# A change to a kernel

A Trainium2 kernel in raw Bass. Each change is traced through the code before it is run; then its result is given, and at the end why.

## The inputs

From the reference program:

~~~python
D_MODEL = 1024
BATCH = 1
SEQ = 256
DEPTH = 1
N_MEM = 256
A_HEADS = 8
A_HEAD_DIM = 64
A_WIDTH = A_HEADS * A_HEAD_DIM
IDX_HEADS = 8
IDX_DIM = 64
TOPK_MAX = 256
Q_BLOCK = 128
CONV_WIDTH = 512
CONV_K = 3
X_HEADS = 4
X_HEAD_DIM = D_MODEL // X_HEADS
D_FF = 2816
ROPE_THETA = 10000.0
EPS = 1e-6
SPLITS = (A_WIDTH, A_HEAD_DIM, A_HEAD_DIM, IDX_HEADS * IDX_DIM, IDX_DIM, IDX_HEADS,
          CONV_WIDTH, CONV_WIDTH, CONV_WIDTH, D_MODEL, D_MODEL)
IN_WIDTH = (A_WIDTH + 2 * A_HEAD_DIM + IDX_HEADS * IDX_DIM + IDX_DIM + IDX_HEADS
            + 3 * CONV_WIDTH + 2 * D_MODEL)
DEPTH_2 = 2
N_A_LAYERS = DEPTH_2 // 2
N_B_LAYERS = DEPTH_2 - N_A_LAYERS
HEAD_DIM = 64
RWKV_HEADS = D_MODEL // HEAD_DIM
D_DECAY_LORA = max(32, int(round(1.8 * D_MODEL ** 0.5 / 32)) * 32)
D_AAA_LORA = max(32, int(round(1.8 * D_MODEL ** 0.5 / 32)) * 32)
D_MV_LORA = max(32, int(round(1.3 * D_MODEL ** 0.5 / 32)) * 32)
GN_EPS = 64e-5
N_Q_HEADS = D_MODEL // HEAD_DIM
def setup_inputs(seed=0):
    out = dict(first_inputs(seed))
    for name, value in second_inputs(seed + 1).items():
        if name != "x":
            out[name + "_2"] = value
    return out
def setup_inputs(seed=0):
    import zlib
    import numpy as np
    out = dict(_drawn_inputs(seed))
    spreads = {}
    factors = {'ffn2_post_g': 3.524,
     'ln_mix_2': 4.888,
     'ln_mlp_2': 3.497,
     'a_w1_2': 8.0,
     'a_w2_2': 8.0,
     'a_a1_2': 4.767,
     'a_a2_2': 4.774,
     'a_gn_g_2': 30.122,
     'a_gn_b_2': 31.937,
     'kv_norm_2': 8.0,
     'k_gain_2': 8.0,
     'b_q_gain_2': 8.0,
     'b_sinks_2': 200.0}
    for name, (base, spread) in spreads.items():
        noise = np.random.default_rng([zlib.crc32(name.encode()), seed]).standard_normal(out[name].shape)
        drawn = base * np.exp(spread * noise) if base else spread * noise
        out[name] = __import__('jax').numpy.asarray(drawn.astype(out[name].dtype))
    for name, factor in factors.items():
        out[name] = (out[name] * factor).astype(out[name].dtype)
    return out
~~~

## The kernel

This version passes the check below. Parts that the changes do not touch are left out, as marked.

~~~python
from contextlib import ExitStack
import numpy as np
import concourse.bass as bass
from concourse import mybir
F32 = mybir.dt.float32
F32R = mybir.dt.float32r
U8 = mybir.dt.uint8
ALU = mybir.AluOpType
ACT = mybir.ActivationFunctionType
AX = mybir.AxisListType.X
P = 128
SEQ = 256
# ... lines 13 to 17 left out
HD = 64
# ... lines 19 to 32 left out
DECAY = float(np.exp(-0.5))
# ... lines 34 to 46 left out
for _n, _w in (("ident", 128), ("cos", 64), ("sin", 64), ("causal", 384), ("invalid", 384), ("dist", 384), ("tri", 129),
               ("ends", 2), ("upper", 512), ("pair", 128), ("ident64", 64)):
# ... lines 49 to 51 left out
LEVELS = 5
HALF = P // 2
def shape_constants():
    c = np.zeros((P, N_CONST), np.float32)
    def put(name, a):
        at, w = CONSTS[name]
        c[:, at:at + w] = a.reshape(P, w)
    i = np.arange(P)
    eye = np.eye(P, dtype=np.float32)
    put("ident", eye)
    inv = np.float32(10000.0) ** (-np.arange(0, HD, 2, dtype=np.float32) / np.float32(HD))
    ang = np.arange(SEQ, dtype=np.float32)[:, None] * inv[None, :]
    put("cos", np.cos(ang).reshape(NT, P, 32).transpose(1, 0, 2).astype(np.float32))
    put("sin", np.sin(ang).reshape(NT, P, 32).transpose(1, 0, 2).astype(np.float32))
    q = np.concatenate([np.repeat(i[:, None], P, 1), np.repeat(i[:, None] + P, SEQ, 1)], 1)
    k = np.concatenate([np.arange(P), np.arange(SEQ)])[None, :]
    put("causal", (k <= q).astype(np.float32))
    put("invalid", np.where(k <= q, 0.0, NONCAUSAL).astype(np.float32))
    dist = q - k
    put("dist", np.where((dist >= 0) & (dist < P), dist, BIG).astype(np.float32))
    s, t = i[:, None], i[None, :]
    before = np.arange(-1, P)[None, :]
# ... lines 74 to 80 stand in the diff
    lev = np.zeros((P, 2, LEVELS + 1, HALF), np.float32)
    for n in range(LEVELS + 1):
        b = 2 ** n
        same = r // (2 * b) == q // (2 * b)
        lev[:, 0, n], lev[:, 1, n] = same & (r // b < q // b), same & (r // b > q // b)
# ... lines 86 to 89 left out
    def one(self, sem=None):
        sem = self.results if sem is None else sem
        if isinstance(sem, Later):
            sem = sem.sem
        self.reached[sem.name] = self.reached.get(sem.name, 0) + 1
        self.last = (sem, self.reached[sem.name])
        return sem, 1
class Later:
    def __init__(self, sem, before):
        self.sem, self.before = sem, before
# ... lines 100 to 107 left out
    def add(self, src, slot=None, parts=None, width=512):
        c = len(self.src)
        slot = self.next if slot is None else slot % SPLIT_SLOTS
# ... lines 111 to 123 left out
def build(nc, a, out):
    with ExitStack() as ctx:
# ... lines 126 to 129 left out
        def sem(name):
            return ctx.enter_context(nc.semaphore(name))
# ... lines 132 to 146 left out
        levels = sb("levels", [P, 2, LEVELS + 1, HALF], U8)
# ... lines 148 to 152 left out
        acc = ps("acc", [P, NT, D])
        gp = ps("gp", [P, NT, 512])
# ... lines 155 to 158 left out
        ident = const("ident")
# ... lines 160 to 186 left out
        def split_hi_one(A, c, loaded, loaded_n, used_n, r, s, parts=None, n=512):
# ... lines 188 to 193 left out
            for n, (j, at, row) in enumerate(parts):
# ... lines 195 to 201 left out
        def split_lo_one(V, c, r, s, parts=None, n=512):
# ... lines 203 to 206 left out
            for n, (j, at, row) in enumerate(parts):
# ... lines 208 to 225 left out
        class Product:
            def __init__(self, w, kts, blocks, gain=None):
                self.blocks, self.kts, self.first = blocks, kts, []
                for c0, n in blocks:
                    self.first.append(len(plan.src))
                    for k in range(0, kts, 2):
                        parts = None if gain is None else [(j, slice(0, n), gain + k + j) for j in range(2)]
# ... lines 233 to 306 left out
        class ToColumns:
            turned, hi, done, done_plain = sem("turned"), sem("cols_hi"), sem("cols_done"), sem("plain_cols_done")
# ... lines 309 to 319 left out
            def pe_token(self, T, t, src, ready):
                T.e.wait_ge(*ready)
                for g in range(2):
# ... lines 323 to 325 left out
                    for k in range(4):
                        mm = T.e.transpose(tp[:, g, k * P:(k + 1) * P], src(t)[:, (4 * g + k) * P:(4 * g + k + 1) * P], ident)
                    mm.then_inc(*T.one(self.turned))
            def act_token(self, A, t, *targets):
                for k in range(self.kts):
                    A.e.wait_ge(self.turned, self.turned0 + 2 * t + k // 4 + 1)
# ... lines 332 to 345 left out
            def pe_wide(self, T, t, g, bank, src, ready):
                T.e.wait_ge(*ready)
                for k in range(4):
                    mm = T.e.transpose(bank[:, k * P:(k + 1) * P], src[:, (4 * g + k) * P:(4 * g + k + 1) * P], ident)
                mm.then_inc(*T.one(self.turned))
            def wide(self, x, t, g):
                return x[:, 4 * g:4 * g + 4, t * P:(t + 1) * P]
            def act_wide(self, A, t, g, bank, x):
                A.e.wait_ge(self.turned, self.turned0 + 2 * t + g + 1)
# ... lines 355 to 363 left out
            def pe_group(self, T, n, src):
                if n >= 2:
                    T.e.wait_ge(*self.done_at(2 * (n - 1)))
                for j in range(2):
                    for t in range(NT):
                        at = (2 * j + t) * P
                        mm = T.e.transpose(tp[:, n % 2, at:at + P], src(2 * n + j, t), ident)
                mm.then_inc(*T.one(self.turned))
# ... lines 372 to 376 left out
            def act_group(self, A, n, x, gain=None):
                A.e.wait_ge(self.turned, self.turned0 + n + 1)
# ... lines 379 to 391 left out
            def act_plain(self, A, x, gain):
                for k in range(self.kts):
                    A.e.wait_ge(self.turned, self.turned0 + k // 2 + 1)
# ... lines 395 to 397 left out
        class PreNorm:
            scaled = sem("norm_scaled")
            def __init__(self, gain, scratch, x, deferred=False, second=None):
                self.rms, self.turn = Rms(), ToColumns(plain=x is None, by_token=deferred, sets=1 if second is None else 2)
                self.gain, self.scratch, self.x, self.deferred = gain, scratch, x, deferred
                self.targets = [(x, gain)] + ([] if second is None else [second])
# ... lines 404 to 486 left out
        class FeedForward:
# ... lines 488 to 569 left out
            def act_middle_token(self, A, i, t):
                if self.gated:
                    A.e.activation(self.silu[:, t, 0:256], gp[:, t, 0:256], ACT.Silu, scale=self.norm.st[:, t:t + 1]).then_inc(self.acted, 1)
                else:
                    A.e.activation(self.silu[:, t, :], gp[:, t, :], ACT.Relu, scale=self.norm.st[:, t:t + 1]).then_inc(self.acted, 1)
# ... lines 575 to 746 left out
            def act_out_token(self, A, t):
                (hi, lo), turned = self.tail_at(t)
                A.e.wait_ge(self.tail_turned, self.tail0 + t + 1)
                A.e.activation(hi, turned, ACT.Copy).then_inc(self.tail_hi, 1)
            def dve_out_token(self, V, t):
                (hi, lo), turned = self.tail_at(t)
                V.e.wait_ge(self.tail_hi, self.tail0 + t + 1)
                V.e.tensor_tensor(lo, turned, hi.bitcast(F32), ALU.subtract).then_inc(self.tail_cols, 1)
# ... lines 755 to 804 left out
        class SetUp:
            def sp(self, sp):
                sp.dma_start(ident, a["consts"][:, 0:P]).then_inc(consts_loaded, 16)
# ... lines 808 to 821 left out
            def sp_rest(self, sp):
                sp.dma_start(consts[:, P:N_CONST], a["consts"][:, P:N_CONST]).then_inc(levels_loaded, 16)
                sp.dma_start(flat(0, 0, 2 * (LEVELS + 1) * HALF), a["levels"]).then_inc(levels_loaded, 16)
            def pe(self, T):
# ... lines 826 to 828 left out
                T.e.transpose(gp[:, 0, 0:n], gain_rows[0][0:n, :], ident[0:n, 0:n]).then_inc(*T.one(gains_turned))
                T.e.transpose(gp[:, 0, n:n + 48], gain_rows[1][0:48, :], ident[0:48, 0:48]).then_inc(*T.one(gains_turned))
            def act(self, A):
                A.e.wait_ge(gains_turned, 2)
                n = GAIN_SPLIT
                A.e.activation(gains[:, 0:n], gp[:, 0, 0:n], ACT.Copy).then_inc(*A.one(gains_ready))
                A.e.activation(gains[:, GAINS["mu"]:GAINS["mu"] + 48], gp[:, 0, n:n + 48], ACT.Copy).then_inc(*A.one(gains_ready))
# ... lines 836 to 839 left out
            def dve_levels(self, V):
                V.e.wait_ge(levels_loaded, 32)
                V.e.tensor_copy(levels[:, :, :, :].rearrange("p a l s -> p (a l s)"), flat(0, 0, 2 * (LEVELS + 1) * HALF)).then_inc(*V.one())
# ... lines 843 to 854 left out
        class Mix:
            BLOCKS = [(512, 512), (1024, 200), (0, 512), (GATE_C, 512), (CONV_IN, 512), (GATE_B, 512),
                      (G_A, 512), (G_A + 512, 512), (G_B, 512), (G_B + 512, 512)]
            def __init__(self):
# ... lines 859 to 868 left out
                self.taken, self.roped, self.turned, self.columns = sem(n + "taken"), sem(n + "roped"), sem(n + "turned"), sem(n + "columns")
# ... lines 870 to 921 left out
            def pe_rows_turn(self, T, bank, slot, at):
# ... lines 923 to 925 left out
                mm.then_inc(*T.one(self.turned))
            def pe_keys_turn(self, T, n, bank, slot, at):
# ... lines 928 to 930 left out
                mm.then_inc(*T.one(self.turned))
# ... lines 932 to 1082 left out
            def act_turned(self, A, n, bank, dst):
                A.e.wait_ge(self.turned, n)
# ... lines 1085 to 1273 left out
            def dve_o_rows(self, V, t):
# ... lines 1275 to 1280 left out
                V.e.tensor_tensor(by_head(self.o_row[t]), by_head(self.side(t)), s.unsqueeze(2).to_broadcast([P, A_HEADS, HD]), ALU.mult).then_inc(*V.one(self.normed))
# ... lines 1282 to 1388 left out
        class MemoryAttention:
            def __init__(self):
# ... lines 1391 to 1398 left out
                self.taken, self.turned, self.columns = Later(mix.taken, 18), Later(mix.turned, 6), Later(mix.columns, 6)
# ... lines 1400 to 1408 left out
            def gp_bank(self, t):
                return gp[:, t, :]
# ... lines 1411 to 1435 left out
            def pe_turn(self, T, n, slot, free):
                T.e.wait_ge(*free)
                for j in range(2):
                    for t in range(NT):
                        k = 2 * (n % 4) + j
                        mm = T.e.transpose(tp[:, n % 2, (2 * j + t) * P:(2 * j + t + 1) * P], rows(slot)[:, t, k * P:(k + 1) * P], ident)
                mm.then_inc(*T.one(self.turned))
            def pe_logits(self, T, n):
                t, g = self.ORDER[n]
                for e in range(2):
                    head = 2 * g + e
                    for j in range(2):
                        mm = T.e.matmul(gp[:, n % 2, e * SEQ:(e + 1) * SEQ], self.q_cols[:, 2 * head + j, t * P:(t + 1) * P],
                                        self.k_cols[:, 2 * head + j, :], start=j == 0, stop=j == 1)
                mm.then_inc(*T.one(self.logit))
            def pe_probs(self, T, head):
# ... lines 1452 to 1454 left out
                for c in range(2):
                    for t in range(NT):
                        mm = T.e.transpose(tp[:, head % 2, (2 * c + t) * P:(2 * c + t + 1) * P], self.probs[:, t, head, c * P:(c + 1) * P], ident)
                mm.then_inc(*T.one(self.p_turned))
            def pe_values(self, T, head):
# ... lines 1460 to 1463 left out
                for j in range(2):
                    for c in range(2):
                        mm = T.e.matmul(gp[:, head % 2, j * SEQ:(j + 1) * SEQ], rows(3)[:, c, head * XHD + j * P:head * XHD + (j + 1) * P],
# ... lines 1467 to 1533 left out
            def act_turn(self, A, n):
                A.e.wait_ge(*stage(self.turned, n + 1))
                x, k = (self.k_cols if n < 4 else self.q_cols), 2 * (n % 4)
                A.e.activation(x[:, k:k + 2, :].rearrange("p k s -> p (k s)"), tp[:, n % 2, :], ACT.Copy).then_inc(*A.one(self.columns))
            def act_exp(self, A, n):
                t, g = self.ORDER[n]
                A.e.wait_ge(*stage(self.maxed, n + 1))
                for e in range(2):
                    head = 2 * g + e
                    at = 4 * t + head
                    A.e.activation(self.probs[:, t, head, :], gp[:, n % 2, e * SEQ:(e + 1) * SEQ], ACT.Exp, scale=XHD ** -0.5,
# ... lines 1545 to 1548 left out
            def act_o(self, A, head):
                A.e.wait_ge(*stage(self.o, head + 1))
                A.e.activation(XA[0][:, 2 * head:2 * head + 2, :].rearrange("p k s -> p (k s)"), gp[:, head % 2, :], ACT.Copy).then_inc(*A.one(self.o_hi))
# ... lines 1552 to 1628 left out
            def dve_max(self, V, n):
# ... lines 1630 to 1632 left out
                V.e.tensor_reduce(m, gp[:, n % 2, :].rearrange("p (h m) -> p h m", h=2), AX, ALU.max, negate=True).then_inc(*V.one())
                V.e.wait_ge(*V.last)
                V.e.tensor_scalar(m, m, XHD ** -0.5, None, ALU.mult).then_inc(*V.one(self.maxed))
            def dve_normed(self, V, n):
# ... lines 1637 to 1641 left out
                V.e.tensor_tensor(p, p, s.unsqueeze(2).to_broadcast([P, 2, SEQ]), ALU.mult).then_inc(*V.one(self.normed))
            def dve_o(self, V, head):
                V.e.wait_ge(*stage(self.o_hi, head + 1))
                at = slice(2 * head, 2 * head + 2)
                hi = XA[0][:, at, :].rearrange("p k s -> p (k s)").bitcast(F32)
                V.e.tensor_tensor(XA[1][:, at, :].rearrange("p k s -> p (k s)"), gp[:, head % 2, :], hi, ALU.subtract).then_inc(*V.one(self.o_done))
# ... lines 1648 to 1692 left out
        class TimeMix:
            R, K, V, W, A, G = range(6)
            GROUPS = R_HEADS // 4
            def __init__(self):
# ... lines 1697 to 1711 left out
                self.prev, self.prev_exp, self.rows_ready, self.turned = sem(n + "prev"), sem(n + "prev_exp"), sem(n + "rows_ready"), sem(n + "turned")
                self.cols, self.pairs, self.masked, self.a_mat = sem(n + "cols"), sem(n + "pairs"), sem(n + "masked"), sem(n + "a_mat")
                self.identity, self.first_x, self.first_y = sem(n + "identity"), sem(n + "first_x"), sem(n + "first_y")
                self.z, self.z_done = [sem(f"{n}z{x}") for x in range(2)], [sem(f"{n}z_done{x}") for x in range(2)]
                self.x, self.x_done = [sem(f"{n}x{x}") for x in range(2)], [sem(f"{n}x_done{x}") for x in range(2)]
                self.inv_y, self.inv_y_done = [sem(f"{n}inv_y{x}") for x in range(2)], [sem(f"{n}inv_y_done{x}") for x in range(2)]
                self.rhs, self.rhs_done, self.u, self.u_done = sem(n + "rhs"), sem(n + "rhs_done"), sem(n + "u"), sem(n + "u_done")
                self.carry, self.carry_done = sem(n + "carry"), sem(n + "carry_done")
                self.y, self.y_done, self.state, self.state_done = sem(n + "y"), sem(n + "y_done"), sem(n + "state"), sem(n + "state_done")
                self.g2_loaded, self.gate, self.centred, self.var = sem(n + "g2_loaded"), sem(n + "gate"), sem(n + "centred"), sem(n + "var")
                self.gn_rstd, self.bonus, self.y_rows, self.squared = sem(n + "gn_rstd"), sem(n + "bonus"), sem(n + "y_rows"), sem(n + "squared")
                self.taken = Later(mix.taken, 30)
                self.h_cols, self.xx, self.xs, self.xs_low = cols(0), cols(1), cols(7), cols(6)
                self.wa = flat(2, 0, 1024).rearrange("p (k n) -> p k n", k=KT)
                self.wa_mu = flat(5, 0, 1024).rearrange("p (k n) -> p k n", k=KT)
# ... lines 1727 to 1741 left out
                self.fm = [[place[:, 1024 * s:1024 * (s + 1)].rearrange("p (j a s) -> p j a s", j=2, a=4) for s in range(2)]
                           for place in (arena[1][:, :], xb[1])]
                self.mt = [place.rearrange("p (m a s) -> p m a s", m=4, a=4) for place in (arena[0][:, :], xb[0])]
                front = mid_f[1]
                self.x_inv = [by_head(flat(3, 0, 256)), by_head(front[:, 0:256])]
                self.y_inv = [by_head(flat(3, 256, 256)), by_head(front[:, 256:512])]
                self.z_buf = [by_head(gain_b[1][:, 512:768]), by_head(front[:, 512:768])]
                self.rhs_buf = [by_head(gain_b[1][:, 0:256]), by_head(flat(3, 1024, 256))]
                self.u_buf = [by_head(gain_b[1][:, 256:512]), by_head(flat(3, 1792, 256))]
# ... lines 1751 to 1802 left out
            def bank(self, q):
                if q == 1:
                    return lambda t: acc[:, t, 0:512]
                return lambda t: (tp if q in (3, 5) else gp)[:, t, :]
# ... lines 1807 to 1810 left out
            def part(self, x, t, g):
# ... lines 1812 to 1814 left out
            def dve_h_cols(self, V, g):
                at = GAINS["ln_mix"] + 4 * g
                V.e.wait_ge(*stage(self.h_turned, g + 1))
                V.e.tensor_tensor(self.part(self.h_cols, 0, g), self.turned_part(g), gains[:, at:at + 4].unsqueeze(2).to_broadcast([P, 4, P]),
# ... lines 1819 to 1826 left out
            def dve_mix_part(self, V, t, g):
                ks, at = slice(4 * g, 4 * g + 4), t * P
# ... lines 1829 to 1840 left out
            def dve_lo_part(self, V, t, g):
                V.e.wait_ge(self.mixed_hi, 2 * t + g + 1)
                V.e.tensor_tensor(self.part(XA[1], t, g), self.part(self.xs, t, g), self.part(XA[0], t, g).bitcast(F32), ALU.subtract).then_inc(*V.one(self.mixed_lo))
            def act_hi_part(self, A, t, g):
                A.e.wait_ge(self.mixed, 2 * t + g + 1)
                A.e.activation(self.part(XA[0], t, g), self.part(self.xs, t, g), ACT.Copy).then_inc(*A.one(self.mixed_hi))
# ... lines 1847 to 1857 left out
            def dve_fold(self, V):
                V.e.wait_ge(self.lora1_loaded, 64)
                for e, n in enumerate((self.W, self.A)):
                    at = GAINS["mu"] + 8 * n
                    V.e.tensor_tensor(self.wa_mu[:, :, 64 * e:64 * e + 64], self.wa[:, :, 64 * e:64 * e + 64],
                                      gains[:, at:at + 8].unsqueeze(2).to_broadcast([P, KT, 64]), ALU.mult).then_inc(*V.one(self.mixed if e else None))
# ... lines 1864 to 1915 left out
            def act_diag(self, A, t):
                A.e.wait_ge(self.pre.rms.ready, NT * self.pre.rms.n + t + 1)
                A.e.activation(self.scaled_ident[:, t, :], ident, ACT.Copy, scale=self.pre.rms.st[:, t:t + 1]).then_inc(*A.one(self.diag))
# ... lines 1919 to 1931 left out
            def pe_r_token(self, T, t, g):
                r = self.prods[0]
                T.e.wait_ge(self.mixed_lo, 2 * t + g + 1)
                for m in range(2 * g, 2 * g + 2):
                    c = r.first[0] + m
                    T.e.wait_ge(lo_done, c + 1)
                    for j in range(2):
                        k = 2 * m + j
                        mm = product(T.e, gp[:, t, :], XA, k, t, plan.split[c], j, 0, 512, k == 0, k == KT - 1)
                    if t == NT - 1:
                        mm.then_inc(chunk_used, 1)
            def pe_wa(self, T):
                T.e.wait_ge(self.lora1_loaded, 64)
                T.e.wait_ge(self.mixed, self.MADE_WA)
                for n, (w, x) in enumerate(((self.wa, self.h_cols), (self.wa_mu, self.xx))):
# ... lines 1947 to 1995 left out
            def pe_rows(self, T):
# ... lines 1997 to 2019 left out
                self.pe_sum(T, 0, lambda b: gp[:, b, :], const("tri")[:, 0:P], self.prev)
# ... lines 2021 to 2023 left out
                self.pe_sum(T, 1, lambda b: gp[:, b, :], const("tri")[:, 0:P], self.prev)
# ... lines 2025 to 2030 left out
            def dve_kk_raw(self, V, b):
# ... lines 2032 to 2034 left out
                V.e.tensor_tensor(self.kk_part(7, b), self.kk_part(5, b), gain_b[1][:, b * 512:(b + 1) * 512].unsqueeze(1).to_broadcast([P, NT, 512]),
# ... lines 2036 to 2042 left out
            def dve_kk_rows(self, V, b):
                V.e.wait_ge(self.kk_rstd, b + 1)
                x = self.by_row_head(self.kk_part(7, b))
                s = self.kk_stat(b).rearrange("p (t h) -> p t h", t=NT).unsqueeze(3).to_broadcast([P, NT, 8, HD])
# ... lines 2047 to 2083 left out
            def pool_rows(self, G):
                for b in range(2):
                    G.e.wait_ge(self.kk_ss, b + 1)
                    s = self.kk_stat(b)
                    G.e.tensor_tensor(s, s, half[:, 0:1].to_broadcast([P, 16]), ALU.pow).then_inc(*G.one(self.kk_rstd))
# ... lines 2089 to 2099 left out
            def act_prev(self, A, t):
                A.e.wait_ge(self.prev, t + 1)
                A.e.activation(rows(0)[:, t, :], gp[:, :, :].rearrange("p b n -> p (b n)"), ACT.Exp).then_inc(*A.one(self.prev_exp))
# ... lines 2103 to 2124 left out
                self.act_decays(A, 1)
                self.take_v_token(A, 0)
                self.act_prev(A, 1)
                A.e.wait_ge(*A.last)
                A.e.activation(self.decay_end, self.decay_end, ACT.Exp).then_inc(*A.one(self.decay_ready))
# ... lines 2130 to 2137 stand in the diff
                at = (4 * g + m) * HD
                return rows(slot)[:, t, at:at + HD]
            def pair_rows(self, slot, t, g, j):
                at = (2 * g + j) * P
                return rows(slot)[:, t, at:at + P]
            def pe_columns(self, T, u):
                s, i, t, g = self.place(u)
                if i:
                    T.e.wait_ge(self.z_done[s], LEVELS * i)
                    T.e.wait_ge(self.rhs_done, u - 1)
                else:
                    T.e.wait_ge(self.prev_exp, NT)
                    T.e.wait_ge(*stage(self.taken, 11 + s))
# ... lines 2151 to 2157 stand in the diff
                s, i, t, g = self.place(u)
                fm = self.fm[i % 2][s]
                T.e.wait_ge(self.cols, 2 * (u + 1))
                if i:
                    T.e.wait_ge(self.y_done, u - 1)
                    T.e.wait_ge(self.state_done, min(u - 1, self.GROUPS))
                for j in range(2):
                    for a in range(2):
                        for e in range(2):
                            part = slice(e * HD, (e + 1) * HD)
                            mm = T.e.matmul(self.stream_banks(s)[2 * j + e][:, 256 * a:256 * a + 256], fm[part, j, 2 + a, :],
                                            fm[part, j, 0:2, :].rearrange("p a s -> p (a s)"), start=True, stop=True)
                            if a:
                                mm.then_inc(*T.one(self.pairs))
            def pe_a_mat(self, T, u):
                s, i, t, g = self.place(u)
# ... lines 2174 to 2183 stand in the diff
                s, i, t, g = self.place(u)
                if n == 0:
                    T.e.wait_ge(self.masked, 4 * u + 4)
# ... lines 2187 to 2194 stand in the diff
                if n == 0:
                    T.e.wait_ge(self.first_y, 2 * (u + 1))
# ... lines 2197 to 2208 stand in the diff
                if t:
                    T.e.wait_ge(self.state_done, u - self.GROUPS + 1)
                for j in range(2):
                    if t:
                        T.e.matmul(tp[:, s, j * P:(j + 1) * P], self.fm[i % 2][s][:, j, 0, :], self.s_buf[:, 2 * g + j, :], start=True, stop=True)
                    for m in (2 * j, 2 * j + 1):
                        mm = T.e.matmul(tp[:, s, m * HD:(m + 1) * HD], self.mt[s][:, m, 2, :], self.head_rows(6, t, g, m), start=t == 0, stop=True,
                                        skip_group_check=t > 0)
                mm.then_inc(*T.one(self.rhs))
            def pe_u_first(self, T, u):
                s, i, t, g = self.place(u)
# ... lines 2220 to 2238 stand in the diff
                T.e.wait_ge(self.u_done, 2 * u + 2)
                if t == 0:
                    for j in range(2):
                        dst = acc[:, s, j * P:(j + 1) * P]
                        T.e.matmul(dst, self.pair_rows(5, t, g, j), self.pair_rows(6, t, g, j), start=True, stop=False)
                        mm = T.e.matmul(dst, self.pair_rows(2, t, g, j), self.u_buf[s][:, 2 * j:2 * j + 2, :].rearrange("p m d -> p (m d)"),
                                        start=False, stop=True)
                    mm.then_inc(*T.one(self.state))
                for j in range(2):
                    if t:
                        T.e.matmul(acc[:, s, 512 + j * P:512 + (j + 1) * P], self.fm[i % 2][s][:, j, 1, :], self.s_buf[:, 2 * g + j, :], start=True, stop=True)
                    for m in (2 * j, 2 * j + 1):
                        dst = acc[:, s, 512 + m * HD:512 + (m + 1) * HD]
                        T.e.matmul(dst, self.mt[s][:, m, 3, :], self.head_rows(6, t, g, m), start=t == 0, stop=False, skip_group_check=t > 0)
                        mm = T.e.matmul(dst, self.mt[s][:, m, 1, :], self.u_buf[s][:, m, :], start=False, stop=True, skip_group_check=t > 0)
                mm.then_inc(*T.one(self.y))
            def spare_bank(self, n):
                return gp[:, 0, :] if n == 0 else tp[:, 0, :]
            def late_bank(self, n):
                return gp[:, 1, :] if n == 0 else tp[:, 1, :]
# ... lines 2259 to 2319 left out
            def act_columns(self, A, u):
# ... lines 2321 to 2323 left out
                for j in range(2):
                    A.e.wait_ge(self.turned, 2 * u + j + 1)
                    A.e.activation(self.fm[i % 2][s][:, j].rearrange("p a s -> p (a s)"), self.stream_banks(s)[2 + j], ACT.Copy).then_inc(*A.one(self.cols))
            def act_identity(self, A, u):
# ... lines 2328 to 2330 left out
                for dst in (self.y_inv[s], self.x_inv[s]):
                    A.e.activation(dst, const("ident64").unsqueeze(1).to_broadcast([P, 4, HALF]), ACT.Copy).then_inc(*A.one(self.identity))
            def act_z(self, A, u, n):
                s = u % 2
                A.e.wait_ge(self.z[s], LEVELS * (u // 2) + n + 1)
                A.e.activation(self.z_buf[s].rearrange("p m d -> p (m d)"), gp[:, s, 0:256], ACT.Copy).then_inc(*A.one(self.z_done[s]))
# ... lines 2337 to 2339 left out
            def act_u(self, A, u, c):
                s, at = u % 2, slice(c * HALF, (c + 1) * HALF)
                A.e.wait_ge(self.u, 2 * u + c + 1)
                A.e.activation(self.u_buf[s][at].rearrange("p m d -> p (m d)"), acc[at, s, 0:256], ACT.Copy).then_inc(*A.one(self.u_done))
# ... lines 2344 to 2386 left out
            def four(self, mask):
                return mask.unsqueeze(1).to_broadcast([P, 4, HALF])
            def dve_masks(self, V, u):
                s = u % 2
                for m in range(4):
                    V.e.wait_ge(self.pairs, 4 * u + m + 1)
                    V.e.tensor_tensor(self.mt[s][:, m].rearrange("p a s -> p (a s)"), self.stream_banks(s)[m], const("upper"), ALU.mult).then_inc(*V.one(self.masked))
            def dve_first(self, V, u):
                s = u % 2
                V.e.wait_ge(self.identity, 2 * (u + 1))
                V.e.wait_ge(self.a_mat, u + 1)
                for e in range(2):
# ... lines 2399 to 2408 stand in the diff
                    V.e.wait_ge(self.x[s], (LEVELS - 1) * i + n + 1)
                    V.e.copy_predicated(self.x_inv[s], self.four(levels[:, 1, n + 1, :]),
                                        acc[:, s, 512:768].rearrange("p (m s) -> p m s", m=4)).then_inc(*V.one(self.x_done[s]))
                V.e.wait_ge(self.inv_y[s], LEVELS * i + n + 1)
                V.e.copy_predicated(self.y_inv[s], self.four(levels[:, 0, n + 1, :]),
                                    acc[:, s, 0:256].rearrange("p (m s) -> p m s", m=4)).then_inc(*V.one(self.inv_y_done[s]))
# ... lines 2415 to 2422 stand in the diff
                    V.e.wait_ge(self.state, u + 1)
                    V.e.wait_ge(self.decay_ready, 1)
                    for j in range(2):
                        c = 2 * g + j
# ... lines 2427 to 2528 left out
            def gn_stat(self, s, n, by_head=False):
                t, h0, h1 = self.PARTS[n]
                s = s[:, 16 * t + h0:16 * t + h1]
                return s.unsqueeze(2).to_broadcast([P, h1 - h0, HD]) if by_head else s
            def act_gn(self, A, n):
                A.e.wait_ge(self.centred, n + 1)
                if n:
                    A.e.wait_ge(self.turned, 2 * self.UNITS)
# ... lines 2537 to 2566 left out
            def dve_bonus(self, V, t):
                hd = lambda x: x.rearrange("p (h d) -> p h d", d=HD)
                if t:
                    V.e.wait_ge(self.turned, 2 * self.UNITS)
                else:
                    V.e.wait_ge(self.y_done, self.GROUPS)
                w = self.bonus_w[:, 16 * t:16 * t + 16].unsqueeze(2).to_broadcast([P, 16, HD])
# ... lines 2574 to 2588 left out
            def pool_gn(self, G, n):
# ... lines 2590 to 2592 left out
                G.e.tensor_tensor(s, s, half[:, 0:1].to_broadcast([P, h1 - h0]), ALU.pow).then_inc(*G.one(self.gn_rstd))
# ... lines 2594 to 2610 left out
        class WindowAttention:
# ... lines 2612 to 2616 left out
            def __init__(self):
# ... lines 2618 to 2623 left out
                for m in range(2):
                    plan.add(self.kv_src(m), parts=[(j, slice(256 * i, 256 * i + 256), self.GKV + 4 * m + 2 * j + i) for j in range(2) for i in range(2)])
# ... lines 2626 to 2657 left out
            def add_q(self, b):
                for m in range(KT // 2):
                    plan.add(two_rows(a["b_wq_2"][0], 2 * m, 512 * b, 512), parts=[(j, slice(0, 512), self.GN + 2 * m + j) for j in range(2)])
# ... lines 2661 to 2676 left out
            def bank(self, n):
                return (gp[:, 0, :], gp[:, 1, :], tp[:, 0, :], tp[:, 1, :])[n]
            def q_bank(self, u):
                return acc[:, u % 2, (u // 2) * 512:(u // 2 + 1) * 512]
            def entry_bank(self, t, g):
                return tp[:, g, :] if t == 0 else gp[:, g, :]
# ... lines 2683 to 2696 left out
            def pool(self, G):
                self.rms.pool(G)
                for n, s in ((1, self.ss_q[:, 0:8]), (2, self.ss_q[:, 8:16]), (3, self.ss_k), (4, self.ss_q[:, 16:24]), (5, self.ss_q[:, 24:32])):
                    G.e.wait_ge(self.ss, n)
                    G.e.tensor_tensor(s, s, half[:, 0:1].to_broadcast([P, s.shape[1]]), ALU.pow).then_inc(*G.one(self.rstd))
# ... lines 2702 to 2714 left out
            def pe_kv(self, T, t):
                for m in range(2):
                    c = self.kv_first + m
                    T.e.wait_ge(lo_done, c + 1)
                    for j in range(2):
                        for i in range(2):
                            k = 4 * m + 2 * j + i
                            mm = product(T.e, gp[:, t, 0:256], XA, k, t, plan.split[c], j, 256 * i, 256, k == 0, k == KT - 1)
                    if t == NT - 1:
                        mm.then_inc(chunk_used, 1)
            def pe_turn_q(self, T, u, free):
                T.e.wait_ge(*stage(*free))
                T.e.wait_ge(self.q_rows, u + 1)
                for k in range(4):
                    mm = T.e.transpose(self.turn_bank(u)[:, k * P:(k + 1) * P], self.q_row[u % 2][:, k * P:(k + 1) * P], ident)
                mm.then_inc(*T.one(self.q_turned))
            def pe_logits(self, T, u, frees):
# ... lines 2732 to 2734 left out
                for i, heads in enumerate(self.PAIRS):
                    T.e.wait_ge(*stage(*frees[i]))
                    for j, head in enumerate(heads):
                        part = slice((head % 2) * HD, (head % 2 + 1) * HD)
                        mm = T.e.matmul(self.logit_bank(u, i)[:, j * keys:(j + 1) * keys], self.q_cols[u][part, head // 2, :],
                                        self.k_cols[part, kv, 0:keys], start=True, stop=True)
                    mm.then_inc(*T.one(self.logit))
            def pe_turn_p(self, T, u, frees):
                for n, (g, c) in enumerate(self.p_groups(u)):
                    T.e.wait_ge(*stage(self.exped, 9 * u + 4 * (g + 1)))
                    T.e.wait_ge(*stage(*frees[n]))
                    for j in range(4):
                        mm = T.e.transpose(self.p_bank(u, n)[:, j * P:(j + 1) * P], self.logits[u][:, 4 * g + j, c * P:(c + 1) * P], ident)
# ... lines 2748 to 2829 left out
            def act_take_kv(self, A):
                A.e.wait_ge(chunk_used, self.kv_first + 2)
                for t in range(NT):
                    A.e.activation(self.kv_rows[:, t, :], gp[:, t, 0:256], ACT.Copy, scale=self.rstd_at(t)).then_inc(*A.one(self.kv_taken))
# ... lines 2834 to 2902 left out
            def dve_q_rows(self, V, u):
# ... lines 2904 to 2906 left out
                V.e.scalar_tensor_tensor(self.by_head(self.q_row[u % 2]), self.by_head(self.q_bank(u)), self.rstd_at(u % 2),
                                         self.ss_q[:, 8 * u:8 * u + 8].unsqueeze(2).to_broadcast([P, 8, HD]), ALU.mult, ALU.mult).then_inc(*V.one(self.q_rows))
# ... lines 2909 to 2916 left out
            def dve_k_rows(self, V):
                V.e.wait_ge(self.rstd, self.SS_K)
                for t in range(NT):
                    k = self.by_head(self.kv_rows[:, t, 0:P])
                    V.e.wait_ge(*V.last)
                    V.e.tensor_tensor(k, k, self.ss_k[:, 2 * t:2 * t + 2].unsqueeze(2).to_broadcast([P, 2, HD]), ALU.mult).then_inc(*V.one())
                    V.e.wait_ge(*V.last)
                    for c in range(2):
                        V.e.tensor_tensor(self.k_twice[:, t, :, c, :], k, self.k_gain.unsqueeze(1).to_broadcast([P, 2, HD]), ALU.mult).then_inc(*V.one(self.k_rows if c else None))
# ... lines 2926 to 3135 left out
def kernel(**inputs):
# ... lines 3137 to 3139 left out
    consts, levels = shape_constants()
# ... lines 3141 to 3147 left out
~~~

## The check

Each version is built for the chip and then run in the instruction-level simulator with its race detector on. The run must end, and the outputs must be finite and agree with the reference within bounds. A version can fail by a data race, a semaphore race, a deadlock, NaN or inf, wrong values, a read of memory that it has not written, or a refusal by the build. The simulator fills memory that was never written with NaN and refuses most reads of bytes that still belong to an earlier tile.

## Change 1, to the kernel above

~~~diff
--- before.py
+++ after.py
@@ -74,7 +74,8 @@
     put("tri", -DECAY * ((s <= before).astype(np.float32) - (s < P // 2).astype(np.float32)))
     put("ends", -DECAY * np.stack([(i >= P // 2), (i < P // 2)], 1).astype(np.float32))
     strict, full = (s < t).astype(np.float32), (s <= t).astype(np.float32)
-    put("upper", np.stack([strict, full, strict, full], 1).astype(np.float32))
+    turned = np.roll(strict, HALF, 1)
+    put("upper", np.stack([turned, full, turned, full], 1).astype(np.float32))
     put("pair", (s // HALF == t // HALF).astype(np.float32))
     r, q = (i % HALF)[:, None], np.arange(HALF)[None, :]
     put("ident64", (r == q).astype(np.float32))
@@ -2130,8 +2131,9 @@
             UNITS = 2 * GROUPS
             def place(self, u):
                 return u % 2, u // 2, u // self.GROUPS, u % self.GROUPS
-            def halves(self):
-                return [(m, slice(c * HALF, (c + 1) * HALF)) for m in range(4) for c in range(2)]
+            def crossed(self):
+                first, second = slice(0, HALF), slice(HALF, P)
+                return (first, second), (second, first)
             def stream_banks(self, s):
                 return acc[:, s, 0:512], acc[:, s, 512:1024], gp[:, s, :], tp[:, s, :]
             def head_rows(self, slot, t, g, m):
@@ -2151,7 +2153,9 @@
                 T.e.wait_ge(self.rows_ready, t + 1)
                 for j in range(2):
                     bank = self.stream_banks(s)[2 + j]
-                    for n, slot in enumerate((7, 4, 2, 5)):
+                    for at, there in self.crossed():
+                        T.e.transpose(bank[:, there], self.pair_rows(7, t, g, j)[at, :], ident[at, at])
+                    for n, slot in enumerate((4, 2, 5), 1):
                         mm = T.e.transpose(bank[:, n * P:(n + 1) * P], self.pair_rows(slot, t, g, j), ident)
                     mm.then_inc(*T.one(self.turned))
             def pe_pairs(self, T, u):
@@ -2174,10 +2178,10 @@
                 fm = self.fm[i % 2][s]
                 T.e.wait_ge(self.masked, 4 * u + 2)
                 for j in range(2):
-                    for c in range(2):
+                    for at, there in self.crossed():
                         for e in range(2):
-                            part, at = slice(e * HD, (e + 1) * HD), slice(c * HALF, (c + 1) * HALF)
-                            mm = T.e.matmul(acc[at, s, e * 512 + j * HALF:e * 512 + (j + 1) * HALF], fm[part, j, 0, at], fm[part, j, 2, at],
+                            part = slice(e * HD, (e + 1) * HD)
+                            mm = T.e.matmul(acc[at, s, e * 512 + j * HALF:e * 512 + (j + 1) * HALF], fm[part, j, 0, there], fm[part, j, 2, at],
                                             start=True, stop=True)
                 mm.then_inc(*T.one(self.a_mat))
             def pe_z(self, T, u, n):
@@ -2187,8 +2191,9 @@
                     T.e.wait_ge(self.first_x, 2 * (u + 1))
                 else:
                     T.e.wait_ge(self.x_done[s], (LEVELS - 1) * i + n)
-                for m, at in self.halves():
-                    mm = T.e.matmul(gp[at, s, m * HALF:(m + 1) * HALF], self.mt[s][at, m, 0, at], self.x_inv[s][at, m, :], start=True, stop=True)
+                for m in range(4):
+                    for at, there in self.crossed():
+                        mm = T.e.matmul(gp[there, s, m * HALF:(m + 1) * HALF], self.mt[s][at, m, 0, there], self.x_inv[s][at, m, :], start=True, stop=True)
                 mm.then_inc(*T.one(self.z[s]))
             def pe_xy(self, T, u, n):
                 s, i, t, g = self.place(u)
@@ -2197,12 +2202,15 @@
                 else:
                     T.e.wait_ge(self.inv_y_done[s], LEVELS * i + n)
                 T.e.wait_ge(self.z_done[s], LEVELS * i + n + 1)
-                if n < LEVELS - 1:
-                    for m, at in self.halves():
-                        mm = T.e.matmul(acc[at, s, 512 + m * HALF:512 + (m + 1) * HALF], self.y_inv[s][at, m, :], self.z_buf[s][at, m, :], start=True, stop=True)
-                    mm.then_inc(*T.one(self.x[s]))
-                for m, at in self.halves():
-                    mm = T.e.matmul(acc[at, s, m * HALF:(m + 1) * HALF], self.z_buf[s][at, m, :], self.y_inv[s][at, m, :], start=True, stop=True)
+                for m in range(4):
+                    at_m = slice(m * HALF, (m + 1) * HALF)
+                    if n < LEVELS - 1:
+                        for at, there in self.crossed():
+                            mm = T.e.matmul(acc[at, s, 512:1024][:, at_m], self.y_inv[s][there, m, :], self.z_buf[s][there, m, :], start=True, stop=True)
+                        if m == 3:
+                            mm.then_inc(*T.one(self.x[s]))
+                    for at, there in self.crossed():
+                        mm = T.e.matmul(acc[there, s, 0:512][:, at_m], self.z_buf[s][there, m, :], self.y_inv[s][there, m, :], start=True, stop=True)
                 mm.then_inc(*T.one(self.inv_y[s]))
             def pe_rhs(self, T, u):
                 s, i, t, g = self.place(u)
@@ -2220,19 +2228,19 @@
                 T.e.wait_ge(self.inv_y_done[s], LEVELS * (i + 1))
                 T.e.wait_ge(self.rhs_done, u + 1)
                 for m in range(4):
-                    mm = T.e.matmul(acc[0:HALF, s, m * HD:(m + 1) * HD], self.y_inv[s][0:HALF, m, :], self.rhs_buf[s][0:HALF, m, :], start=True, stop=True)
+                    mm = T.e.matmul(acc[0:HALF, s, m * HD:(m + 1) * HD], self.y_inv[s][HALF:P, m, :], self.rhs_buf[s][HALF:P, m, :], start=True, stop=True)
                 mm.then_inc(*T.one(self.u))
             def pe_carry(self, T, u):
                 s = u % 2
                 T.e.wait_ge(self.u_done, 2 * u + 1)
                 for m in range(4):
-                    mm = T.e.matmul(acc[HALF:P, s, 512 + m * HD:512 + (m + 1) * HD], self.mt[s][0:HALF, m, 0, HALF:P], self.u_buf[s][0:HALF, m, :], start=True, stop=True)
+                    mm = T.e.matmul(acc[0:HALF, s, 512 + m * HD:512 + (m + 1) * HD], self.mt[s][0:HALF, m, 0, 0:HALF], self.u_buf[s][0:HALF, m, :], start=True, stop=True)
                 mm.then_inc(*T.one(self.carry))
             def pe_u_second(self, T, u):
                 s = u % 2
                 T.e.wait_ge(self.carry_done, u + 1)
                 for m in range(4):
-                    mm = T.e.matmul(acc[HALF:P, s, m * HD:(m + 1) * HD], self.y_inv[s][HALF:P, m, :], self.rhs_buf[s][HALF:P, m, :], start=True, stop=True)
+                    mm = T.e.matmul(acc[HALF:P, s, m * HD:(m + 1) * HD], self.y_inv[s][0:HALF, m, :], self.rhs_buf[s][0:HALF, m, :], start=True, stop=True)
                 mm.then_inc(*T.one(self.u))
             def pe_y(self, T, u):
                 s, i, t, g = self.place(u)
@@ -2399,10 +2407,9 @@
                     src = acc[:, s, e * 512:e * 512 + 2 * HALF].rearrange("p (j d) -> p j d", j=2)
                     V.e.copy_predicated(self.x_inv[s][:, e::2, :], levels[:, 1, 0, :].unsqueeze(1).to_broadcast([P, 2, HALF]), src).then_inc(*V.one(self.first_x))
                 V.e.wait_ge(self.masked, 4 * u + 4)
-                for c in range(2):
-                    at = slice(c * HALF, (c + 1) * HALF)
-                    V.e.copy_predicated(self.y_inv[s][at], levels[at, 0, 0, :].unsqueeze(1).to_broadcast([HALF, 4, HALF]),
-                                        self.mt[s][at, :, 0, at]).then_inc(*V.one(self.first_y))
+                for at, there in self.crossed():
+                    V.e.copy_predicated(self.y_inv[s][there], levels[at, 0, 0, :].unsqueeze(1).to_broadcast([HALF, 4, HALF]),
+                                        self.mt[s][at, :, 0, there]).then_inc(*V.one(self.first_y))
             def dve_xy(self, V, u, n):
                 s, i = u % 2, u // 2
                 if n < LEVELS - 1:
@@ -2415,8 +2422,8 @@
             def dve_carry(self, V, u):
                 s = u % 2
                 V.e.wait_ge(self.carry, u + 1)
-                r = self.rhs_buf[s][HALF:P].rearrange("p m d -> p (m d)")
-                V.e.tensor_tensor(r, r, acc[HALF:P, s, 512:768], ALU.add).then_inc(*V.one(self.carry_done))
+                r = self.rhs_buf[s][0:HALF].rearrange("p m d -> p (m d)")
+                V.e.tensor_tensor(r, r, acc[0:HALF, s, 512:768], ALU.add).then_inc(*V.one(self.carry_done))
             def dve_state(self, V, u):
                 s, i, t, g = self.place(u)
                 if t == 0:
~~~

### Trace

1. The hunks, in order.
 - `shape_constants`: the "upper" mask becomes [turned, full, turned, full], with `turned = np.roll(strict, HALF, 1)`; the width stays 512.
 - `halves` gives way to `crossed`, which yields (0:64, 64:128) and then (64:128, 0:64).
 - `pe_columns`: the slot-7 transpose is split into two half-row transposes into `bank[:, 0:128]`, where bank is gp[s] or tp[s]; slots 4, 2, 5 keep offsets 128, 256, 384.
 - `pe_a_mat`: the stationary columns are `there`.
 - `pe_z`: the output goes to gp partitions `there`.
 - `pe_xy`: x and y matmuls are interleaved by m; rows come from `there`, in acc banks 0 and 1 of s.
 - `pe_u_first`, `pe_carry`, `pe_u_second`: the partition halves are swapped.
 - `dve_first`: y_inv is written on `there` from mt on `at`.
 - `dve_carry`: works on partitions 0:64.

2. Layout of fm. Trip 1 reads `pair_rows(7)[0:64, :]` and writes bank columns 64:128. Trip 2 reads tokens 64:128 and writes columns 0:64. The shapes are in [64,128], identity [64,64], out [128,64]. `ident[64:128, 64:128]` is the unit block and starts on the input's partition. Together they fill all 128 columns, so `act_columns` copies no unwritten bytes. fm[:, j, 0, c] then holds token (c+64)%128.

3. Does the mask follow? `pe_pairs` takes `fm[part, j, 2 + a, :]` as stationary and `fm[part, j, 0:2, :]` as moving. Columns 0:128 of each a block carry rolled tokens and 128:256 natural ones. turned[s, c] = strict[s, (c-64)%128], so column 0 is masked as token 64 and column 64 as token 0. The mask has period 256, matching a=0 and a=1. The values agree.

4. `pe_a_mat`: for at=0:64, `fm[part, j, 0, 64:128]` holds tokens 0:64, and `fm[part, j, 2, 0:64]` holds the same tokens. The output is on partitions 0:64, as before. Row tile e goes to bank e through `e * 512`, so two row tiles never share a bank here. x_inv keeps the natural halves.

5. `dve_first`: mt[0:64, :, 0, 64:128] holds keys 0:64 and queries 0:64, the diagonal block. It goes to y_inv[64:128]. Are the operands legal? Mask `levels[at, ...]` and data `mt[s][at, ...]` start on the same partition, so the two-SBUF-input quadrant warning does not apply between them. The output starts elsewhere; the Trainium skill's Vector page tracks input and output start quadrants separately and treats a change as a hold. The level masks use `r = i % HALF`, so both halves agree. Two first_y increments remain, matching `2 * (u + 1)`.

6. `pe_z`: at=0:64 gives stationary mt[0:64, m, 0, 64:128], moving x_inv[0:64], output gp[64:128]. at=64:128 gives output gp[0:64]. The row tiles differ, but so do the output quadrants. z_buf[there] holds block at, alongside y_inv[there].

7. `pe_xy`, m=0, at=0:64: x reads y_inv and z_buf on 64:128 and writes acc[0:64] in bank 1; y reads the same rows and writes acc[64:128] in bank 0. The second trip uses rows 0:64 and writes bank 1 on 64:128 and bank 0 on 0:64. Within each bank the row tiles have disjoint quadrants. Middle m's repeat this at columns 64 and 128.
 At m=3 and n<4, `mm.then_inc(*T.one(self.x[s]))` follows the last x matmul; y finishes afterwards and increments inv_y. At n=4 only y runs. The counts per unit stay 4 and 5. Could DVE's x copy meet a y write still running? It reads bank 1 and y writes bank 0. Overwriting x_inv is safe because x and y of this level read only y_inv and z_buf, while `pe_z` n was finished before `z_done`. y_inv is overwritten only after inv_y, which follows every reader of the level.

8. `pe_rhs`: stationary mt[:, m, 2, :] and fm[:, j, 0, :] are both rolled, so rhs partitions 64:128 hold tokens 0:64. `pe_u_first` takes y_inv[64:128] and rhs_buf[64:128], both block 0, and writes acc[0:64]. `pe_carry` takes mt[0:64, m, 0, 0:64], keys 0:64 and queries 64:128, and writes acc[0:64, s, 512:]. `dve_carry` adds it to rhs_buf[0:64], which holds tokens 64:128. `pe_u_second` uses y_inv[0:64] and writes acc[64:128]. u_buf is natural, as `pe_y` needs with mt slots 1 and 3.

9. Do the swapped PSUM regions collide? `act_u` c=0 reads bank 0 on 0:64 after u reaches 2u+1; carry waits `u_done` 2u+1 and uses bank 1. `pe_u_second` waits `carry_done` and writes bank 0 on 64:128, disjoint from the first half. The waits close this.

10. Back to the two transposes of step 2, for u=0, j=0. The first has its operand on partitions 0:64, row groups 0 and 1; the second on 64:128, row groups 2 and 3. Each has 128 stationary columns, so both outputs cover partitions 0:128 of the same bank gp[:, 0, :], in columns 64:128 and 0:64. Nothing stands between them: no wait, and no matmul using all rows.
 Do disjoint columns save it? The Trainium skill's PSUM page says that different row tiles cannot access one bank at the same time and that software must synchronise them. It reports a collision for two TensorE writes from different row tiles of one tiling mode into one bank × quadrant. Its TensorE page says tiles with different row groups run concurrently, starts about 4 ns apart, and in-order completion does not separate their writes.

11. Does other printed code keep this rule? `pe_pairs` sends e=0 to bank 2j and e=1 to bank 2j+1, `pe_a_mat` separates by `e * 512`, and `pe_z` and `pe_xy` separate by output quadrants. The old `pe_columns` used all 128 rows per transpose, so each overlapped its neighbour's row groups. The new pair is the first printed place with two row tiles, all four quadrants and one bank. It recurs for tp at j=1 and for every unit. The following slot-4 transpose takes all rows and cannot repair the pair before it.

12. Weighing. Token order, masks, inverses, carries and semaphore counts all close, so wrong values, deadlock and unwritten reads have no support. What remains is the unordered pair of row-tile writes into one PSUM bank in `pe_columns`, met at the first unit. The code fixes this overlap on every unit, though whether the race detector models concurrency between row tiles is not visible. The forecast is a PSUM bank conflict at the two half-row transposes, with a pass possible if PE writes are held to be ordered by their queue.

Verdict before the run: it fails with a data race (chance of passing: 39 in 100).

### Result

The version failed with a data race.

~~~text
PsumBankConflict: PSUM bank conflict (core 0): PE WRITE(gp) and the earlier PE WRITE(gp) both use PSUM bank 4, partitions 0-31, and nothing orders them: the earlier instruction is PE instruction #3375 and engine PE is only synchronized with PE instructions through #3374. PSUM collision: two Tensor Engine matmuls from different row tiles (stationary operands at SBUF partitions 0 and 64, tiling mode 64x128) write the same PSUM bank quadrant (partitions 0-127 and 0-127) without ordering. The PE array runs different row tiles of one tiling mode concurrently; on trn2 this is NRT error 1004 (PSUM_COLLISION) at 4 or more fp32 columns per matmul and silently wrong sums at 1-2 columns.
Prior Instruction I-7982 :  PE Matmult wait:S[rwkv_rows_ready]>=1 out=[dt.float32@gp_set+64:[[1024, 128], [1, 64]]] in=[dt.float32@sb_consts_set:[[2243, 64], [1, 64]], dt.float32@sb_arena7_set:[[2048, 64], [1, 128]]] start_tensor_calc=True stop_tensor_calc=True is_transpose=True tile_size=(64, 128) tile_position=(0, 0) 
Current Instruction I-7983 :  PE Matmult out=[dt.float32@gp_set:[[1024, 128], [1, 64]]] in=[dt.float32@sb_consts_set+143616:[[2243, 64], [1, 64]], dt.float32@sb_arena7_set+131072:[[2048, 64], [1, 128]]] start_tensor_calc=True stop_tensor_calc=True is_transpose=True tile_size=(64, 128) tile_position=(64, 0) 
~~~

## Trying a fix

Step 10 found this: I-7982 and I-7983 are the two half-row slot-7 transposes in `pe_columns`, with stationary rows at partitions 0 and 64, both writing partitions 0-127 of PSUM bank 4 (`gp`). The rolled columns must come from stationaries covering all 128 rows.

~~~diff
--- before.py
+++ after.py
@@ -2155,5 +2155,5 @@
                     bank = self.stream_banks(s)[2 + j]
                     for at, there in self.crossed():
-                        T.e.transpose(bank[:, there], self.pair_rows(7, t, g, j)[at, :], ident[at, at])
+                        T.e.matmul(bank[:, there], self.pair_rows(7, t, g, j), ident[:, at], start=True, stop=True)
                     for n, slot in enumerate((4, 2, 5), 1):
                         mm = T.e.transpose(bank[:, n * P:(n + 1) * P], self.pair_rows(slot, t, g, j), ident)
~~~

Each matmul now takes all 128 token rows and selects 64 of them through `ident[:, at]`, so both use the same full row tile and write the same rolled columns; the increment on the slot-5 transpose still covers them. New risks are fp32 rounding of a plain matmul against a transpose, small since each sum has one nonzero term, and a later fault that the first one hid. The row-tile bookkeeping of the other crossed matmuls closes, so a pass is likely. Chance of passing: 84 in 100.

The patched version passed the check.

The run confirms that two matmuls with 128-row stationaries pass the check with the rolled layout kept; it was not run on a chip. The patch cures the fault, giving up the half-row tiles and transpose mode for slot 7. "must come from stationaries covering all 128 rows" is too strong: a completion wait between the half-row writes would also order them. No second printed place needs mending.

## Why change 1 failed

The rule comes from the message and from the PSUM page of the Trainium skill: two TensorE writes from different row tiles of one tiling mode may not run unordered into one PSUM bank and quadrant. Before the change, the slot-7 transpose took all 128 rows, so it had no second row tile. A chip would be harmed: the skill page measured error 1004 at 4 or more fp32 columns, and each of these writes 64.

The trace in hindsight. The forecast was right. Step 10 decided it, with the shared bank and the missing wait; step 11 holds too, in its comparison with the row-tiled sites that separate by bank or by output quadrant. The result settles the doubt in step 12, "whether the race detector models concurrency between row tiles is not visible": it does, and for such a pair it does not take queue order as ordering. The recurrence at tp and on later units was not reached in the failing version. The patched version keeps the rolled layout, which supports steps 3 to 9 in the simulator.

To carry over. When a full-row transpose or matmul is split into partial-row ones, check each pair from different row tiles of one tiling mode for a shared PSUM bank and quadrant; without a completion wait or an explicit drain between them, neither disjoint columns nor PE queue order protects them.
